# A change to a kernel

A Trainium2 kernel in raw Bass. Each change is traced through the code before it is run; then its result is given, and at the end why.

## The inputs

From the reference program:

~~~python
D_MODEL = 2048
BATCH = 1
SEQ = 256
DEPTH = 1
PLE_DIM = 256
BLK = 128
EPS = 1e-6
A_HEAD_DIM = 128
A_WIDTH = D_MODEL // 2
A_HEADS = A_WIDTH // A_HEAD_DIM
A_BRANCHES = ((128, 1), (512, 4), (2048, 16))
B_HEAD_DIM = 64
B_WIDTH = D_MODEL - A_WIDTH
B_HEADS = B_WIDTH // B_HEAD_DIM
B_GROUP = 8
B_KV_HEADS = B_HEADS // B_GROUP
B_WINDOW = 128
MIX_WIDTH = A_WIDTH + B_WIDTH
IN_COLS = 3 * A_WIDTH + B_WIDTH + 2 * B_KV_HEADS * B_HEAD_DIM
N_GROUPS = 4
EXPERTS_PER_GROUP = 8
N_EXPERTS = N_GROUPS * EXPERTS_PER_GROUP
TOP_K = 2
D_EXPERT = D_MODEL // 8
DEPTH_2 = 2
N_REC = (DEPTH_2 + 1) // 2
N_ATT = DEPTH_2 // 2
RG_WIDTH = 2048
RG_HEADS = 8
RG_BLOCK = RG_WIDTH // RG_HEADS
CONV_WIDTH = 4
RG_C = 8.0
HG_HEADS = 16
HG_DK = 128
HG_DV = 128
HG_QK = HG_HEADS * HG_DK
HG_WIDTH = HG_HEADS * HG_DV
HG_CHUNK = 64
REC_IN = 2 * RG_WIDTH + 2 * HG_QK + 2 * HG_WIDTH
REC_OUT = RG_WIDTH + HG_WIDTH
ATT_HEADS = 8
ATT_DH = 128
ATT_QK = ATT_HEADS * 2 * ATT_DH
ATT_BLOCK = 128
def setup_inputs(seed=0):
    out = dict(first_inputs(seed))
    for name, value in second_inputs(seed + 1).items():
        if name != "x":
            out[name + "_2"] = value
    return out
def setup_inputs(seed=0):
    import zlib
    import numpy as np
    out = dict(_drawn_inputs(seed))
    spreads = {}
    factors = {'g_ple': 8.0,
     'b_grp': 4.508,
     'b_exp': 3.9,
     'rec_norm_2': 7.664,
     'rg_conv_b_2': 3.224,
     'rg_b_gate_a_2': 8.0,
     'rg_b_gate_x_2': 8.0,
     'hg_out_norm_2': 8.0,
     'att_norm_2': 8.0,
     'att_q_norm_2': 8.0,
     'att_k_norm_2': 8.0,
     'att_sub_norm_2': 8.0}
    for name, (base, spread) in spreads.items():
        noise = np.random.default_rng([zlib.crc32(name.encode()), seed]).standard_normal(out[name].shape)
        drawn = base * np.exp(spread * noise) if base else spread * noise
        out[name] = __import__('jax').numpy.asarray(drawn.astype(out[name].dtype))
    for name, factor in factors.items():
        out[name] = (out[name] * factor).astype(out[name].dtype)
    return out
~~~

## The kernel

This version passes the check below. Parts that the changes do not touch are left out, as marked.

~~~python
from contextlib import ExitStack, contextmanager
import math
import numpy as np
import concourse.bass as bass
from concourse import mybir
F32 = mybir.dt.float32
F32R = mybir.dt.float32r
I32 = mybir.dt.int32
U32 = mybir.dt.uint32
ALU = mybir.AluOpType
ACT = mybir.ActivationFunctionType
AX = mybir.AxisListType
P = 128
D = 2048
T = 256
NT = T // P
KD = D // P
W = 512
UNIT_K = 2
RING = 4
UNITS = KD // UNIT_K
# ... lines 22 to 28 left out
N_GROUPS = 4
PER_GROUP = 8
N_EXPERTS = 32
D_EXPERT = 256
ROUTES = N_GROUPS + N_EXPERTS
# ... lines 34 to 67 left out
    at, n = {}, 0
    for name, a in parts.items():
        at[name] = (n, a.shape[1])
# ... lines 71 to 111 left out
def program(nc, d, tab_at, out):
    ctx = ExitStack()
    with ctx:
        def sb(name, shape, dt=F32):
            return ctx.enter_context(nc.sbuf_tensor(name, shape, dt))
        def sem(name):
            return ctx.enter_context(nc.semaphore(name))
# ... lines 119 to 121 left out
        x_hi = sb("x_hi", [P, KD, T], F32R)
        x_lo = sb("x_lo", [P, KD, T], F32R)
        y_hi = sb("y_hi", [P, KD, T], F32R)
        y_lo = sb("y_lo", [P, KD, T], F32R)
        e_hi = sb("e_hi", [P, D], F32R)
        e_lo = sb("e_lo", [P, D], F32R)
# ... lines 128 to 134 left out
        rows = sb("rows", [P, 16 + 36 + 128 * 3 + 256])
# ... lines 136 to 138 left out
        mix = ctx.enter_context(nc.psum_tensor("mix", [P, 4, W], F32))
# ... lines 140 to 142 left out
        ident = kept("ident")
        def wk(a, n):
            return work[:, a:a + n]
        def bank(b, a=0, n=W):
            return mix[:, b, a:a + n]
        vec_names = ["g_mix", "g_moe", "g_ple", "rec_norm_2", "att_norm_2", "rg_lambda_2", "rg_b_gate_a_2",
                     "rg_b_gate_x_2"]
        col = {n: cols[:, KD * i:KD * i + KD] for i, n in enumerate(vec_names)}
# ... lines 151 to 153 left out
        route_b = rows[:, 16:52]
        hg_gain = rows[:, 52:180]
        q_gain = rows[:, 180:308]
        k_gain = rows[:, 308:436]
        sub_gain = rows[:, 436:692]
        raw_ready = [sem(f"raw_ready{i}") for i in range(RING)]
        low_ready = sem("low_ready")
# ... lines 161 to 166 stand in the diff
        vecs_ready = sem("vecs_ready")
        def load_unit(sp, fl, j, sources):
# ... lines 169 to 173 left out
        def load_chunk(sp, fl, wt, row, c0, units=UNITS, n=W):
# ... lines 175 to 178 left out
        def high(act, fl, j):
# ... lines 180 to 182 left out
            act.activation(w_hi[:, slot], raw[:, slot], ACT.Copy).then_inc(high_ready, 1)
        def low(dve, fl, j):
# ... lines 185 to 187 left out
        def splits(part, eng, fl, units=UNITS, hooks=None, last=False):
            for j in range(units):
                if hooks and j in hooks:
                    hooks[j]()
                if not last or j + RING < units:
                    part(eng, fl, j + RING)
            fl.next(units)
        def chunk_done(eng, fl, units_after=0):
            eng.wait_ge(unit_used, fl.unit(-units_after) + RING)
        def chunk_ps(fl, chunks_after=0):
            return out_ps[(fl.c - 1 - chunks_after) % 2]
        def product(pe, fl, acts, units=UNITS, n=W, tiles=NT, by_channel=False, hooks=None):
# ... lines 200 to 228 left out
        x_parts = tokens_of(x_hi, x_lo)
        y_parts = tokens_of(y_hi, y_lo)
        class Norm:
# ... lines 232 to 260 stand in the diff
                act.wait_ge(norm_s["turned"], nm.turns + f + 1)
                for kk in range(2):
                    k = 2 * f + kk
                    g = {"scale": col[nm.gain][:, k:k + 1]} if nm.gain else {}
                    i = act.activation(x_hi[:, k, :], bank(f % 4, kk * T, T), ACT.Copy, **g)
                i.then_inc(norm_s["high"], 1)
        def norm_dve(dve, nm):
# ... lines 268 to 273 stand in the diff
                dve.wait_ge(norm_s["high"], nm.turns + f + 1)
                for kk in range(2):
# ... lines 276 to 282 left out
                i.then_inc(norm_s["low"], 1)
        def norm_fill(pe, nm, f):
            if f >= 4:
                pe.wait_ge(norm_s["low"], nm.turns + f - 3)
            for kk in range(2):
                for t in range(NT):
# ... lines 289 to 297 stand in the diff
                pe.wait_ge(norm_s["low"], nm.turns + KD // 2)
        FIRST_FILLS = 6
        def norm_hooks(pe, nm):
            def at_unit(j):
                if j == 1:
                    for f in range(FIRST_FILLS, KD // 2):
                        norm_fill(pe, nm, f)
                pe.wait_ge(norm_s["low"], nm.turns + j + 1)
            return {j: lambda j=j: at_unit(j) for j in range(UNITS)}
# ... lines 307 to 348 left out
        def attn_hooks(chunk, first, step_a, step_b):
            hooks = {0: first} if first else {}
            for n, p in enumerate(STEP_AT):
                for q, step in ((p, step_a), (p + 1, step_b)):
                    j = q - UNITS * (chunk - 2)
                    if 0 <= j < UNITS:
                        hooks[j] = lambda n=n, step=step, before=hooks.get(j): (before and before(), step(n))
            return hooks
# ... lines 357 to 378 left out
            def turn_probs(n):
                pe.wait_ge(s_exp, n + 1)
                if n:
                    pe.wait_ge(s_ptc, n)
                for b in range(3):
                    m = pe.transpose(bank(2, b * P, P), probs[n % 2][:, b * P:b * P + P], ident)
                m.then_inc(s_pt, 1)
# ... lines 386 to 430 left out
        def act_attn_b(act):
            def step(n):
# ... lines 433 to 438 left out
                e = act.activation(pr[:, T:SCORE], pr[:, T:SCORE], ACT.Exp, bias=nm[:, 0:1],
                                   accum_out=den[:, 0:1])
# ... lines 441 to 498 left out
        def add_to_h(dve, fl, c, last=False):
            chunk_done(dve, fl)
            hs = h[:, :, c * W:(c + 1) * W]
            dve.tensor_tensor(hs, chunk_ps(fl)[:], hs, ALU.add).then_inc(out_free, 1)
            if last:
# ... lines 504 to 511 stand in the diff
        m_off = tile2(6792, ROUTES)
# ... lines 513 to 533 left out
        m_hi, m_lo = (a[:].rearrange("p k t -> p (k t)").rearrange("p (t d) -> p t d", t=NT) for a in (y_hi, y_lo))
        m_rows = sem("moe_rows")
        m_split_hi = sem("moe_rows_high")
        r_whi = sem("route_weights_high")
# ... lines 538 to 543 stand in the diff
        r_dm = sem("route_top_shifted")
# ... lines 545 to 568 left out
        def route_dve(dve):
            dr = dve.drain
            lg, le = logits[:, :, 0:N_GROUPS], logits[:, :, N_GROUPS:ROUTES]
            idx = kept("index")
            idx_g = idx[:, 0:N_GROUPS].unsqueeze(1).to_broadcast([P, NT, N_GROUPS])
# ... lines 574 to 580 stand in the diff
                dr()
# ... lines 582 to 642 left out
            dve.tensor_scalar(bases[:, N_GROUPS:N_GROUPS + 1], ovf_f[:, 1:2], 2.0 * P, float(P), ALU.mult, ALU.add)
# ... lines 644 to 661 stand in the diff
            pe.matmul(bank(1, 0, N_GROUPS), before, g_one[:, 0, :], start=True, stop=True)
# ... lines 663 to 832 left out
        decay = small[:, 32:48]
        wait_carrier = small[:, 95:96]
        sp_t = [small[:, 48 + 16 * i:64 + 16 * i] for i in range(3)]
        c_hi, c_lo = (a[:, 0:4 * T].rearrange("p (n t) -> p n t", n=4) for a in (e_hi, e_lo))
        rg = {n: sem("rg_" + n) for n in ("x", "conv", "chigh", "clow", "silu", "gates", "rate", "exp", "sq",
                                          "root", "y", "yhigh", "ylow", "lam")}
        def pe_rg(pe, fl):
            for g in range(4):
# ... lines 841 to 843 left out
                for hh in range(2):
                    product(pe, fl, [lambda k, a=a: a[:, 2 * hh + k, :] for a in (c_hi, c_lo)], units=1,
                            by_channel=True)
        def act_rg(act, fl):
# ... lines 848 to 865 left out
            def rate_exp(g):
                act.wait_ge(rg["rate"], g + 1)
                act.activation(rg_a, rg_r, ACT.Exp, scale=-1.0)
                act.activation(rg_t, rg_r, ACT.Tanh).then_inc(rg["exp"], 1)
            def root(g):
                act.wait_ge(rg["sq"], g + 1)
                act.activation(rg_t, rg_u, ACT.Sqrt).then_inc(rg["root"], 1)
            def y_high(g):
                act.wait_ge(rg["y"], g + 1)
                act.activation(y_hi[:, bass.ds(g * 4, 4), :], rg_y, ACT.Copy).then_inc(rg["yhigh"], 1)
            recurrence = lambda g: {0: lambda: gates(g, 1), 2: lambda: rate_exp(g), 3: lambda: root(g),
                                    5: lambda: y_high(g)}
            for g in range(4):
# ... lines 879 to 881 left out
                act.activation(rg_s, by_channel(fl), ACT.Silu).then_inc(out_free, 1)
                splits(high, act, fl, units=1)
                gates(g, 0)
                splits(high, act, fl, units=1)
# ... lines 886 to 891 stand in the diff
                dve.wait_ge(rg["x"], g + 1)
# ... lines 893 to 902 left out
                dve.drain().then_inc(rg["conv"], 1)
            def conv_low(g):
                dve.wait_ge(rg["chigh"], g + 1)
                dve.tensor_tensor(c_lo, rg_c, c_hi, ALU.subtract).then_inc(rg["clow"], 1)
            def rates(g):
                dve.wait_ge(rg["gates"], g + 1)
# ... lines 909 to 912 left out
            def squares(g):
# ... lines 914 to 926 left out
            def y_low(g):
                dve.wait_ge(rg["yhigh"], g + 1)
                dve.tensor_tensor(y_lo[:, bass.ds(g * 4, 4), :], rg_y, y_hi[:, bass.ds(g * 4, 4), :],
                                  ALU.subtract).then_inc(rg["ylow"], 1)
# ... lines 931 to 961 left out
        hg = {n: sem("hg_" + n) for n in ("loads", "free", "f", "abs", "ln", "logk", "kexp", "arg", "exp",
                                          "parts", "scores", "masked", "o", "sq", "var", "root", "y", "turned",
# ... lines 964 to 972 stand in the diff
                if (p + shift) // UNITS == chunk:
                    j = p + shift - UNITS * chunk
                    hooks[j] = lambda l=l, first=hooks.get(j): (first and first(), level(l))
# ... lines 976 to 981 left out
        def pe_hg(pe, fl):
# ... lines 983 to 999 left out
            def outputs(g):
# ... lines 1001 to 1007 left out
            def turn(g):
# ... lines 1009 to 1012 left out
                m.then_inc(hg["turned"], 1)
            def group(g, last):
                at_ = TAIL_AT[last]
                tail = {at_ + SCORES_AFTER[last]: lambda: outputs(g), at_ + (5 if last else 7): lambda: turn(g)}
                if last:
                    tail[at_ + 6] = lambda: pe.wait_ge(hg["ylow"], g + 1)
                hooks = lambda chunk: hg_hooks(chunk, last, SCORES_AFTER[last], lambda l: scores(g, l), tail)
                product(pe, fl, x_parts, hooks=hooks(0))
                product(pe, fl, x_parts, hooks=hooks(1))
                if last:
# ... lines 1023 to 1029 stand in the diff
            return hg_groups(pe, fl, first, group)
        def act_hg(act, fl):
            def q_out(g):
                chunk_done(act, fl)
                act.activation(hq, by_channel(fl), ACT.Silu).then_inc(out_free, 1)
            def f_out(g):
                chunk_done(act, fl)
                act.activation(hf, by_channel(fl), ACT.Copy).then_inc(out_free, 1)
                act.drain().then_inc(hg["f"], 1)
            def v_out(g):
                chunk_done(act, fl)
                act.activation(hv_rows, chunk_ps(fl)[:], ACT.Copy).then_inc(out_free, 1)
            def s_out(g):
                chunk_done(act, fl)
                act.activation(hs_rows, chunk_ps(fl)[:], ACT.Silu).then_inc(out_free, 1)
# ... lines 1045 to 1049 left out
            def level(g, l):
# ... lines 1051 to 1053 left out
                else:
                    act.wait_ge(hg["arg"], g * (NL - 1) + l)
                    act.activation(flat(he), flat(he), ACT.Exp).then_inc(hg["exp"], 1)
            def out_squares(g):
                act.wait_ge(hg["o"], g + 1)
                for t in range(NT):
                    m = act.activation(hsq[:, t, :], bank(t), ACT.Square)
                m.then_inc(hg["sq"], 1)
            def out_root(g):
                act.wait_ge(hg["var"], g + 1)
                act.activation(h_root, h_var, ACT.Sqrt).then_inc(hg["root"], 1)
            def y_high(g):
                act.wait_ge(hg["turned"], g + 1)
                act.activation(y_hi[:, bass.ds(g * 4, 4), :], mix[:, 2:4, :].rearrange("p a (n t) -> p (a n) t", t=T),
                               ACT.Copy).then_inc(hg["yhigh"], 1)
            def group(g, last):
                at_ = TAIL_AT[last]
                others = {0: lambda: f_out(g), 1: lambda: log_part(g), 8: lambda: v_out(g), 16: lambda: s_out(g),
# ... lines 1072 to 1078 stand in the diff
                if last:
                    return hooks(2)
                splits(high, act, fl, hooks=hooks(2))
                splits(high, act, fl, hooks=hooks(3))
# ... lines 1083 to 1086 left out
        def dve_hg(dve, fl):
# ... lines 1088 to 1114 left out
            def level(g, l):
# ... lines 1116 to 1118 left out
                if l < NL - 1:
# ... lines 1120 to 1130 left out
                    q_out, q_in, k_out, k_in = (halves(a) for a in (hqp, hq, hkp, hk))
# ... lines 1132 to 1156 left out
            def out_var(g):
                dve.wait_ge(hg["sq"], g + 1)
                dve.tensor_reduce(h_ssq.rearrange("p (t n) -> p t n", t=NT), hsq.rearrange("p t (n d) -> p t n d", d=P),
                                  AX.X, ALU.add)
                dr()
                dve.tensor_scalar(h_var, h_ssq, 1.0 / P, EPS, ALU.mult, ALU.add).then_inc(hg["var"], 1)
# ... lines 1163 to 1173 left out
            def y_low(g):
                dve.wait_ge(hg["yhigh"], g + 1)
                dve.tensor_tensor(y_lo[:, bass.ds(g * 4, 4), :], mix[:, 2:4, :].rearrange("p a (n t) -> p (a n) t", t=T),
                                  y_hi[:, bass.ds(g * 4, 4), :], ALU.subtract).then_inc(hg["ylow"], 1)
# ... lines 1178 to 1215 left out
        at = {n: sem("att_" + n) for n in ("loads", "free", "lam", "lamexp", "sq", "var", "root", "rows",
                                           "turned", "copied", "scores", "read", "max", "exp", "mixed", "pturned",
                                           "pcopied", "o", "osq", "ovar", "oroot", "y", "yturned", "yhigh", "ylow",
                                           "s")}
        lam2, lam = small[:, 48:50], small[:, 50:51]
# ... lines 1221 to 1233 left out
        def pe_att(pe, fl):
# ... lines 1235 to 1251 left out
            def turn_probs(g, hh):
                pe.wait_ge(at["mixed"], g * 2 + hh + 1)
                for b in range(3):
                    m = pe.transpose(bank(2 - 2 * hh, b * P, P), t_a[hh][:, b * P:b * P + P], ident)
                m.then_inc(at["pturned"], 1)
            def outputs(g, hh):
                pe.wait_ge(at["pcopied"], g * 2 + hh + 1)
                ch = slice(hh * T, hh * T + T)
                pt, b = t_pt[hh], 3 - 2 * hh
                pe.matmul(bank(b, T, T), pt[:, 0:P], t_v[:, 0, ch], start=True, stop=False)
                pe.matmul(bank(b, T, T), pt[:, P:T], t_v[:, 1, ch], start=False, stop=True)
                pe.matmul(bank(b, 0, T), pt[:, T:SCORE], t_v[:, 0, ch], start=True, stop=True).then_inc(at["o"], 1)
            def turn_y(g, hh):
                pe.wait_ge(at["y"], g * 2 + hh + 1)
                for q in range(2):
                    for t in range(NT):
                        m = pe.transpose(bank(2 - 2 * hh, q * T + t * P, P), t_ys[hh][:, t, q * P:q * P + P], ident)
                m.then_inc(at["yturned"], 1)
            def group(g, last):
                product(pe, fl, x_parts, hooks={6: lambda: turn(g, 0)})
# ... lines 1272 to 1285 stand in the diff
            act.activation(lam2, lam2, ACT.Exp).then_inc(at["lamexp"], 1)
            def head_rows(g, n):
# ... lines 1288 to 1291 left out
                act.activation(t_sq, chunk_ps(fl)[:], ACT.Square).then_inc(out_free, 1)
# ... lines 1293 to 1296 left out
            def copy_turned(g, n):
                act.wait_ge(at["turned"], g * 2 + n + 1)
                act.activation((t_q, t_k)[n], mix[:, 2:4, :].rearrange("p a (n t) -> p (a n) t", t=T),
                               ACT.Copy).then_inc(at["copied"], 1)
            def v_out(g):
                chunk_done(act, fl)
                act.activation(t_v, chunk_ps(fl)[:], ACT.Copy).then_inc(out_free, 1)
            def s_out(g):
                chunk_done(act, fl)
                act.activation(t_s, chunk_ps(fl)[:], ACT.Silu).then_inc(out_free, 1)
                act.drain().then_inc(at["s"], 1)
            def exps(g, n):
                act.wait_ge(at["max"], g * 4 + n + 1)
                act.activation(t_p[n][:, 0:T], t_p[n][:, 0:T], ACT.Exp, bias=t_nm[n][:, 1:2],
                               accum_out=t_den[n][:, 1:2])
                act.activation(t_p[n][:, T:SCORE], t_p[n][:, T:SCORE], ACT.Exp, bias=t_nm[n][:, 0:1],
                               accum_out=t_den[n][:, 0:1]).then_inc(at["exp"], 1)
            def copy_probs(g, hh):
                act.wait_ge(at["pturned"], g * 2 + hh + 1)
                act.activation(t_pt[hh], bank(2 - 2 * hh, 0, SCORE), ACT.Copy).then_inc(at["pcopied"], 1)
            def out_squares(g, hh):
                act.wait_ge(at["o"], g * 2 + hh + 1)
                for t in range(NT):
                    act.activation(t_sq[:, t, 0:T], bank(3 - 2 * hh, t * T, T), ACT.Square,
                                   accum_out=o_ssq[hh][:, t:t + 1])
                act.drain().then_inc(at["osq"], 1)
            def out_root(g, hh):
                act.wait_ge(at["ovar"], g * 2 + hh + 1)
                act.activation(o_root[hh], o_var[hh], ACT.Sqrt).then_inc(at["oroot"], 1)
            def y_high(g, hh):
                act.wait_ge(at["yturned"], g * 2 + hh + 1)
                act.activation(y_hi[:, bass.ds(g * 4 + 2 * hh, 2), :],
                               bank(2 - 2 * hh).rearrange("p (n t) -> p n t", t=T), ACT.Copy).then_inc(at["yhigh"], 1)
            def group(g, last):
                splits(high, act, fl, hooks={0: lambda: head_rows(g, 0), 2: lambda: head_root(g, 0),
                                             7: lambda: copy_turned(g, 0)})
                splits(high, act, fl, hooks={0: lambda: head_rows(g, 1), 2: lambda: head_root(g, 1),
# ... lines 1334 to 1347 stand in the diff
            dve.wait_ge(at["loads"], 32)
# ... lines 1349 to 1353 left out
            dve.drain().then_inc(at["lam"], 1)
# ... lines 1355 to 1395 left out
            def gate_rows(g):
                dve.wait_ge(at["s"], g + 1)
                for t in range(NT):
                    v = t_s[:, t, :].rearrange("p (a d) -> p a d", d=2 * P)
                    dve.scalar_tensor_tensor(v, v, 1.0 - LAM_INIT, sub_gain.unsqueeze(1).to_broadcast([P, 2, 2 * P]),
                                             ALU.mult, ALU.mult)
            def maxima(g, n):
# ... lines 1403 to 1411 left out
            def mixed(g, hh):
# ... lines 1413 to 1424 left out
                dve.drain().then_inc(at["mixed"], 1)
            def out_var(g, hh):
                dve.wait_ge(at["osq"], g * 2 + hh + 1)
                dve.tensor_scalar(o_var[hh], o_ssq[hh], 1.0 / (2 * P), 1e-5, ALU.mult, ALU.add).then_inc(at["ovar"], 1)
            def y_rows(g, hh):
# ... lines 1430 to 1436 left out
            def y_low(g, hh):
                dve.wait_ge(at["yhigh"], g * 2 + hh + 1)
                ys = bass.ds(g * 4 + 2 * hh, 2)
                dve.tensor_tensor(y_lo[:, ys, :], bank(2 - 2 * hh).rearrange("p (n t) -> p n t", t=T), y_hi[:, ys, :],
                                  ALU.subtract).then_inc(at["ylow"], 1)
# ... lines 1442 to 1457 stand in the diff
            def group(g, last):
# ... lines 1459 to 1462 left out
            att_groups(sp, fl, lambda: load_chunk(sp, fl, w, 0, 0), group)
# ... lines 1464 to 1476 stand in the diff
                load_chunk(sp, fl, wt, row, c * W)
        fin_ready = sem("h_ready")
        fin_sum = sem("stored")
        block = ctx.enter_context(nc.Block())
# ... lines 1481 to 1487 stand in the diff
                sp.dma_start(vrows[16 * i:16 * i + 16, 0, :], d[n].rearrange("a (k p) -> (a k) p", p=P)).then_inc(
# ... lines 1489 to 1519 left out
        def _(pool):
            pool.dma_start(sinks, d["sinks"][0].partition_broadcast(P)).then_inc(row_loads, 16)
            pool.dma_start(route_b[:, 0:N_GROUPS], d["b_grp"][0].partition_broadcast(P)).then_inc(row_loads, 16)
# ... lines 1523 to 1526 left out
                pool.dma_start(dst, d[n][0].partition_broadcast(P)).then_inc(row_loads, 16)
# ... lines 1528 to 1533 stand in the diff
            pool.wait_ge(region_free, 1)
            pool.dma_start(gain_row, d["g_moe"][0].partition_broadcast(P)).then_inc(moe_loads, 16)
            with nc.allow_non_contiguous_dma(reason="router weights have short rows"):
                pool.dma_start(route_raw[:, :, 0:N_GROUPS],
# ... lines 1538 to 1543 stand in the diff
            pool.wait_ge(hg["free"], 1)
# ... lines 1545 to 1554 left out
        @block.tensor
# ... lines 1556 to 1566 stand in the diff
                for j in range(UNITS):
# ... lines 1568 to 1582 left out
            step_a, step_b = pe_attn_a(pe), pe_attn_b(pe)
            for n, (name, _) in enumerate(W_IN):
# ... lines 1585 to 1599 stand in the diff
                moe_pe(pe, fl, g)
            with fl.optional(pe, flag, MOE_UNITS, MOE_CHUNKS):
                moe_pe(pe, fl, N_GROUPS)
            norm_pe(pe, norms["ple"])
# ... lines 1604 to 1615 left out
            sum_pe(pe, fl, {6: lambda: pe.wait_ge(rg["ylow"], 4)})
            sum_pe(pe, fl, pe_hg(pe, fl))
            norm_pe(pe, norms["att"], fills=FIRST_FILLS)
            sum_pe(pe, fl, pe_att(pe, fl))
# ... lines 1620 to 1631 stand in the diff
                if name == "kvb":
                    for g in range(2):
                        lo_, hi_ = g * B_DIM, (g + 1) * B_DIM
                        act.activation(kb[lo_:hi_, g, :], chunk_ps(fl)[lo_:hi_, 0, 0:T], ACT.Copy)
# ... lines 1636 to 1641 left out
                act.activation(dst, src, ACT.Copy).then_inc(p1_copied, 1)
                act.drain().then_inc(out_free, 1)
            step_a, step_b = act_attn_a(act), act_attn_b(act)
            for n in range(len(W_IN)):
                first = (lambda n=n: proj_out(W_IN[n - 1][0])) if n else None
                splits(high, act, fl, hooks=attn_hooks(n, first, step_a, step_b))
                if n == 1:
# ... lines 1649 to 1665 stand in the diff
            for b in range(4):
# ... lines 1667 to 1673 left out
            act.activation(pt_hi, bank(0).rearrange("p (n t) -> p n t", t=T), ACT.Copy).then_inc(pt_high, 1)
# ... lines 1675 to 1684 left out
            for c in range(D // W):
                splits(high, act, fl, units=1)
                pp_out(c)
            for c in range(D // W):
# ... lines 1689 to 1698 stand in the diff
            norm_act(act, norms["att"])
            sum_act(act, fl, act_att(act, fl), last=True)
        @block.vector
        def _(dve):
            fl = Flow()
            dve.nop().then_inc(low_ready, RING)
# ... lines 1705 to 1734 stand in the diff
            for b in range(4):
# ... lines 1736 to 1743 left out
            dve.tensor_tensor(pt_lo, bank(0).rearrange("p (n t) -> p n t", t=T), pt_hi, ALU.subtract).then_inc(pt_low, 1)
# ... lines 1745 to 1752 left out
            for c in range(D // W):
                splits(low, dve, fl, hooks={0: lambda c=c: gate_out(c - 1)} if c else None)
            gate_out(D // W - 1)
            norm_stats_dve(dve, norms["final"])
            dve.wait_ge(norm_s["scale"], norms["final"].n + 1)
# ... lines 1758 to 1785 stand in the diff
            sum_dve(dve, fl, head)
            sum_dve(dve, fl, dve_hg(dve, fl))
            dve.drain().then_inc(at["free"], 1)
            norm_dve(dve, norms["att"])
# ... lines 1790 to 1807 left out
~~~

## The check

Each version is built for the chip and then run in the instruction-level simulator with its race detector on. The run must end, and the outputs must be finite and agree with the reference within bounds. A version can fail by a data race, a semaphore race, a deadlock, NaN or inf, wrong values, a read of memory that it has not written, or a refusal by the build. The simulator fills memory that was never written with NaN and refuses most reads of bytes that still belong to an earlier tile. The race detector takes semaphore waits and drains, with what follows from them, as order. Queue order serves between TensorE's matmuls and transposes, except in the row-tile case below; on another engine it does not order a compute instruction's write after an earlier compute instruction's read, whatever the distance. It also counts as data races, when nothing orders them, two engines on one PSUM bank and 32-partition quadrant, reads included; two matmuls from different row tiles of one tiling mode into one bank and quadrant; and two Pool instructions in which different Q7 cores both read or both write the same 16 partitions, the cores being counted from each operand's start partition. A wait on an engine's compute instruction covers its earlier compute instructions. Most reads of SBUF or PSUM bytes last written under another tensor's name are refused, padding included.

## Change 1, to the kernel above

~~~diff
--- before.py
+++ after.py
@@ -161,6 +161,7 @@
         high_ready = sem("high_ready")
         unit_used = sem("unit_used")
         out_free = sem("out_free")
+        x_loaded = sem("x_loaded")
         start_loads = sem("start_loads")
         row_loads = sem("row_loads")
         vecs_turned = sem("vecs_turned")
@@ -232,29 +233,32 @@
             def __init__(self, gain, squares, norms_before, rows_before, turns_before):
                 self.gain, self.squares = gain, squares
                 self.n, self.rows, self.turns = norms_before, rows_before, (turns_before or 0) * (KD // 2)
-        norms = {"mix": Norm("g_mix", 4096, 0, 0, 0), "moe": Norm(None, 9216, 1, None, 1),
-                 "ple": Norm("g_ple", 8704, 2, 1, 2), "final": Norm(None, 8704, 3, None, None),
-                 "rec": Norm("rec_norm_2", 8704, 4, 2, 3), "att": Norm("att_norm_2", 4096, 5, 3, 4)}
+        norms = {"mix": Norm("g_mix", 4096, 0, 0, 0), "moe": Norm("g_moe", 9216, 1, 1, 1),
+                 "ple": Norm("g_ple", 8704, 2, 2, 2), "final": Norm(None, 8704, 3, None, None),
+                 "rec": Norm("rec_norm_2", 8704, 4, 3, 3), "att": Norm("att_norm_2", 4096, 5, 4, 4)}
         norm_s = {n: sem(f"norm_{n}") for n in ("h", "sums", "var", "root", "scale", "rows0", "rows1", "turned", "high",
                                            "low")}
         sum_sq, var, root, scale = (small[:, 2 * i:2 * i + 2] for i in range(4))
         xn = wk(0, NT * D).rearrange("p (t d) -> p t d", t=NT)
         def norm_stats_act(act, nm):
             act.wait_ge(norm_s["h"], nm.n + 1)
-            for t in range(NT):
-                act.activation(wk(nm.squares, D), h[:, t, :], ACT.Square, accum_out=sum_sq[:, t:t + 1])
-                act.drain()
+            act.activation(wk(nm.squares, D), h[:, 0, :], ACT.Square, accum_out=sum_sq[:, 0:1])
             act.drain().then_inc(norm_s["sums"], 1)
             act.wait_ge(norm_s["var"], nm.n + 1)
             act.activation(root, var, ACT.Sqrt).then_inc(norm_s["root"], 1)
         def norm_stats_dve(dve, nm):
             dve.drain().then_inc(norm_s["h"], 1)
+            dve.tensor_tensor_reduce(xn[:, 1, :], h[:, 1, :], h[:, 1, :], 1.0, 0.0, ALU.mult, ALU.add,
+                                     accum_out=sum_sq[:, 1:2])
+            dve.drain()
             dve.wait_ge(norm_s["sums"], nm.n + 1)
             dve.tensor_scalar(var, sum_sq, 1.0 / D, EPS, ALU.mult, ALU.add).then_inc(norm_s["var"], 1)
             dve.wait_ge(norm_s["root"], nm.n + 1)
             dve.reciprocal(scale, root).then_inc(norm_s["scale"], 1)
         def norm_act(act, nm):
             norm_stats_act(act, nm)
+            norm_rows_act(act, nm)
+        def norm_rows_act(act, nm):
             act.wait_ge(norm_s["scale"], nm.n + 1)
             act.activation(xn[:, 0, :], h[:, 0, :], ACT.Copy, scale=scale[:, 0:1]).then_inc(norm_s["rows0"], 1)
             for f in range(KD // 2):
@@ -268,6 +272,7 @@
             norm_stats_dve(dve, nm)
             dve.wait_ge(norm_s["scale"], nm.n + 1)
             dve.tensor_scalar(xn[:, 1, :], h[:, 1, :], scale[:, 1:2], None, ALU.mult).then_inc(norm_s["rows1"], 1)
+            dve.wait_ge(vecs_ready, 1)
             norm_low(dve, nm)
         def norm_low(dve, nm):
             for f in range(KD // 2):
@@ -289,9 +294,9 @@
                     k = 2 * f + kk
                     i = pe.transpose(bank(f % 4, kk * T + t * P, P), xn[:, t, k * P:k * P + P], ident)
             i.then_inc(norm_s["turned"], 1)
-        def norm_pe(pe, nm, rows=None, fills=KD // 2):
-            for rows_of in [rows] if rows else [norm_s["rows0"], norm_s["rows1"]]:
-                pe.wait_ge(rows_of, (nm.rows or 0) + 1)
+        def norm_pe(pe, nm, fills=KD // 2):
+            for rows_of in (norm_s["rows0"], norm_s["rows1"]):
+                pe.wait_ge(rows_of, nm.rows + 1)
             for f in range(fills):
                 norm_fill(pe, nm, f)
             if fills == KD // 2:
@@ -504,8 +509,8 @@
                 dve.drain().then_inc(fin_ready, 1)
         gain_row = wk(4096, D)
         route_raw = wk(6144, KD * ROUTES).rearrange("p (k n) -> p k n", n=ROUTES)
-        route_hi = e_hi[:, 0:KD * ROUTES].rearrange("p (k n) -> p k n", n=ROUTES)
-        route_lo = e_lo[:, 0:KD * ROUTES].rearrange("p (k n) -> p k n", n=ROUTES)
+        route_hi, route_lo = (a[:].rearrange("p (k n) -> p k n", n=P) for a in (e_hi, e_lo))
+        logits_t = wk(11264, T)[0:ROUTES, :]
         def tile2(a, n):
             return wk(a, NT * n).rearrange("p (t n) -> p t n", t=NT)
         logits = tile2(6720, ROUTES)
@@ -538,6 +543,10 @@
         r_wlo = sem("route_weights_low")
         moe_loads = sem("moe_loads")
         region_free = sem("attention_memory_free")
+        m_split_lo = sem("moe_rows_low")
+        e_cleared = sem("route_padding_cleared")
+        r_by_route = sem("route_logits_by_route")
+        r_copied = sem("route_logits_copied")
         r_out = sem("route_logits")
         r_gsub = sem("route_group_shifted")
         r_gexp = sem("route_group_exp")
@@ -574,7 +583,7 @@
             idx_e = idx.unsqueeze(1).to_broadcast([P, NT, N_EXPERTS])
             dve.wait_ge(r_out, 1)
             for t in range(NT):
-                dve.tensor_tensor(logits[:, t, :], bank(0, 64 * t, ROUTES), route_b, ALU.add)
+                dve.tensor_tensor(logits[:, t, :], bank(2, 64 * t, ROUTES), route_b, ALU.add)
             dr()
             def first_max(values, n, top, hit, cnd, at, one, idx_ap):
                 dve.tensor_reduce(top, values, AX.X, ALU.max)
@@ -644,18 +653,33 @@
             dve.memset(bases[:, N_GROUPS + 1:], 16.0 * P)
             dve.tensor_copy(ovf[:], ovf_f)
             dve.drain().then_inc(r_done, 1)
+        def route_high(act):
+            act.wait_ge(e_cleared, 1)
+            act.wait_ge(moe_loads, 48)
+            act.activation(route_hi[:, :, 0:ROUTES], route_raw, ACT.Copy).then_inc(r_whi, 1)
+        def route_low(dve):
+            dve.wait_ge(r_whi, 1)
+            dve.tensor_tensor(route_lo[:, :, 0:ROUTES], route_raw, route_hi[:, :, 0:ROUTES],
+                              ALU.subtract).then_inc(r_wlo, 1)
         def route_act(act):
+            act.wait_ge(r_by_route, 1)
+            act.activation(logits_t, bank(0, 0, T)[0:ROUTES, :], ACT.Copy).then_inc(r_copied, 1)
+            act.wait_ge(m_rows, 1)
+            act.activation(m_hi, xn, ACT.Copy).then_inc(m_split_hi, 1)
             act.wait_ge(r_gsub, 1)
             act.activation(g_exp, g_exp, ACT.Exp).then_inc(r_gexp, 1)
             act.wait_ge(r_dm, 1)
             act.activation(e2, dm, ACT.Exp).then_inc(r_de, 1)
         def route_pe(pe):
             pe.wait_ge(r_wlo, 1)
+            for k in range(KD):
+                for q, (lhs, rhs) in enumerate(((route_hi, x_hi), (route_hi, x_lo), (route_lo, x_hi))):
+                    m = pe.matmul(bank(0, 0, T), lhs[:, k, :], rhs[:, k, :], start=k == 0 and q == 0,
+                                  stop=k == KD - 1 and q == 2)
+            m.then_inc(r_by_route, 1)
+            pe.wait_ge(r_copied, 1)
             for t in range(NT):
-                for k in range(KD):
-                    for q, (lhs, rhs) in enumerate(((x_hi, route_hi), (x_hi, route_lo), (x_lo, route_hi))):
-                        m = pe.matmul(bank(0, 64 * t, ROUTES), lhs[:, k, t * P:t * P + P], rhs[:, k, :],
-                                      start=k == 0 and q == 0, stop=k == KD - 1 and q == 2)
+                m = pe.transpose(bank(2, 64 * t, ROUTES), logits_t[:, t * P:(t + 1) * P], ident[0:ROUTES, 0:ROUTES])
             m.then_inc(r_out, 1)
             pe.wait_ge(r_one, 1)
             before, ones = kept("before"), kept("ones")
@@ -886,6 +910,33 @@
             return recurrence(3)
         def by_channel(fl):
             return chunk_ps(fl)[:].rearrange("p a (b t) -> p (a b) t", t=T)
+        def rg_lambda(act):
+            act.activation(sp_t[0], col["rg_lambda_2"], ACT.Abs)
+            act.drain()
+            act.activation(sp_t[0], sp_t[0], ACT.Exp, scale=-1.0).then_inc(rg["lam"], 1)
+        def rg_decay(dve):
+            dve.wait_ge(rg["lam"], 1)
+            x_, z_, s_ = sp_t
+            dve.tensor_scalar(z_, x_, 2.0, None, ALU.add)
+            dve.drain()
+            dve.reciprocal(s_, z_)
+            dve.drain()
+            dve.tensor_tensor(z_, x_, s_, ALU.mult)
+            dve.drain()
+            dve.tensor_tensor(x_, z_, z_, ALU.mult)
+            dve.memset(s_, 1.0 / 17)
+            dve.drain()
+            for n in range(15, 0, -2):
+                dve.tensor_tensor(s_, s_, x_, ALU.mult)
+                dve.drain()
+                dve.tensor_scalar(s_, s_, 1.0 / n, None, ALU.add)
+                dve.drain()
+            dve.tensor_tensor(s_, s_, z_, ALU.mult)
+            dve.tensor_scalar(x_, col["rg_lambda_2"], -1.0, 0.0, ALU.mult, ALU.max)
+            dve.drain()
+            dve.scalar_tensor_tensor(s_, s_, 2.0, x_, ALU.mult, ALU.add)
+            dve.drain()
+            dve.tensor_scalar(decay, s_, 8.0, None, ALU.mult)
         def dve_rg(dve, fl):
             dve.memset(rg_x[:, :, 0:PAD], 0.0)
             def conv(g):
@@ -964,9 +1015,9 @@
                                           "yhigh", "ylow")}
         h_ssq, h_var, h_root, h_scale = (small[:, 16 + 8 * i:24 + 8 * i] for i in range(4))
         NL = len(LEVELS) + 2
-        LEVEL_AT = {False: tuple(range(2, 20, 2)), True: (2, 3, 5, 6, 8, 9, 11, 12, 14)}
+        LEVEL_AT = {False: tuple(range(3, 21, 2)), True: (2, 3, 5, 6, 8, 9, 11, 12, 14)}
         SCORES_AFTER = {False: 2, True: 1}
-        TAIL_AT = {False: 20, True: 16}
+        TAIL_AT = {False: 21, True: 16}
         def hg_hooks(chunk, last, shift, level, others):
             hooks = {p - UNITS * chunk: f for p, f in others.items() if p // UNITS == chunk}
             for l, p in enumerate(LEVEL_AT[last]):
@@ -1023,7 +1074,6 @@
                     return hooks(2)
                 product(pe, fl, x_parts, by_channel=True, hooks=hooks(2))
                 product(pe, fl, x_parts, by_channel=True, hooks=hooks(3))
-                pe.wait_ge(hg["ylow"], g + 1)
             def first():
                 for _ in range(2):
                     product(pe, fl, x_parts, by_channel=True)
@@ -1072,7 +1122,7 @@
                           at_ + 2: lambda: out_squares(g), at_ + 3: lambda: out_root(g),
                           at_ + (6 if last else 7): lambda: y_high(g)}
                 if not last:
-                    others[24] = lambda: q_out(g)
+                    others[24] = lambda: (q_out(g), out_root(g))
                 hooks = lambda chunk: hg_hooks(chunk, last, 0, lambda l: level(g, l), others)
                 splits(high, act, fl, hooks=hooks(0))
                 splits(high, act, fl, hooks=hooks(1))
@@ -1272,14 +1322,12 @@
                 product(pe, fl, x_parts, hooks={6: lambda: turn(g, 1)})
                 product(pe, fl, x_parts, hooks={1: lambda: scores(g, 0), 2: lambda: scores(g, 1),
                                                 4: lambda: scores(g, 2), 5: lambda: scores(g, 3)})
-                tail = {1: lambda: turn_probs(g, 0), 2: lambda: outputs(g, 0), 3: lambda: turn_probs(g, 1),
-                        4: lambda: outputs(g, 1), 5: lambda: turn_y(g, 0), 7: lambda: turn_y(g, 1)}
+                tail = {1: lambda: turn_probs(g, 0), 2: lambda: (outputs(g, 0), turn_probs(g, 1)),
+                        3: lambda: outputs(g, 1)}
                 if last:
-                    tail[6] = lambda: (turn_y(g, 1), pe.wait_ge(at["ylow"], g * 2 + 2))
-                    del tail[7]
-                    return tail
-                product(pe, fl, x_parts, hooks=tail)
-                pe.wait_ge(at["ylow"], g * 2 + 2)
+                    return {**tail, 5: lambda: turn_y(g, 0),
+                            6: lambda: (turn_y(g, 1), pe.wait_ge(at["ylow"], g * 2 + 2))}
+                product(pe, fl, x_parts, hooks={**tail, 6: lambda: turn_y(g, 0), 7: lambda: turn_y(g, 1)})
             return att_groups(pe, fl, lambda: product(pe, fl, x_parts, hooks=norm_hooks(pe, norms["att"])), group)
         def act_att(act, fl):
             act.wait_ge(at["lam"], 1)
@@ -1334,14 +1382,12 @@
                                              7: lambda: copy_turned(g, 1)})
                 splits(high, act, fl, hooks={0: lambda: v_out(g), 3: lambda: exps(g, 0), 4: lambda: exps(g, 1),
                                              6: lambda: exps(g, 2), 7: lambda: exps(g, 3)})
-                tail = {0: lambda: s_out(g), 2: lambda: copy_probs(g, 0), 3: lambda: out_squares(g, 0),
-                        4: lambda: (copy_probs(g, 1), out_root(g, 0)), 5: lambda: out_squares(g, 1),
-                        6: lambda: (y_high(g, 0), out_root(g, 1))}
+                tail = {0: lambda: s_out(g), 1: lambda: copy_probs(g, 0),
+                        2: lambda: (copy_probs(g, 1), out_squares(g, 0)), 3: lambda: out_squares(g, 1),
+                        4: lambda: (out_root(g, 0), out_root(g, 1))}
                 if last:
-                    tail[6] = lambda: (y_high(g, 0), out_root(g, 1), y_high(g, 1))
-                    return tail
-                splits(high, act, fl, hooks=tail)
-                y_high(g, 1)
+                    return {**tail, 6: lambda: (y_high(g, 0), y_high(g, 1))}
+                splits(high, act, fl, hooks={**tail, 6: lambda: y_high(g, 0), 7: lambda: y_high(g, 1)})
             return att_groups(act, fl, lambda: splits(high, act, fl), group)
         def dve_att(dve, fl):
             dr = dve.drain
@@ -1442,16 +1488,13 @@
             def group(g, last):
                 splits(low, dve, fl, hooks={1: lambda: head_scale(g, 0), 3: lambda: head_norm(g, 0)})
                 splits(low, dve, fl, hooks={1: lambda: head_scale(g, 1), 3: lambda: head_norm(g, 1)})
-                splits(low, dve, fl, hooks={2: lambda: maxima(g, 0), 3: lambda: maxima(g, 1),
-                                            5: lambda: maxima(g, 2), 6: lambda: maxima(g, 3)})
-                tail = {0: lambda: mixed(g, 0), 1: lambda: gate_rows(g), 2: lambda: mixed(g, 1),
-                        4: lambda: (out_var(g, 0), y_rows(g, 0)),
-                        6: lambda: (out_var(g, 1), y_rows(g, 1), y_low(g, 0))}
+                splits(low, dve, fl, hooks={2: lambda: maxima(g, 0), 3: lambda: maxima(g, 1), 5: lambda: maxima(g, 2),
+                                            6: lambda: maxima(g, 3), 7: lambda: mixed(g, 0)})
+                tail = {0: lambda: mixed(g, 1), 1: lambda: gate_rows(g),
+                        4: lambda: (out_var(g, 0), out_var(g, 1), y_rows(g, 0), y_rows(g, 1))}
                 if last:
-                    tail[6] = lambda: (out_var(g, 1), y_rows(g, 1), y_low(g, 0), y_low(g, 1))
-                    return tail
-                splits(low, dve, fl, hooks=tail)
-                y_low(g, 1)
+                    return {**tail, 6: lambda: (y_low(g, 0), y_low(g, 1))}
+                splits(low, dve, fl, hooks={**tail, 6: lambda: y_low(g, 0), 7: lambda: y_low(g, 1)})
             return att_groups(dve, fl, lambda: splits(low, dve, fl), group)
         def sp_att(sp, fl):
             w = d["att_w_in_2"][0]
@@ -1464,13 +1507,15 @@
         def sum_pe(pe, fl, head=None):
             for c in range(D // W):
                 product(pe, fl, y_parts, hooks=None if c else head)
-        def sum_act(act, fl, head=None, last=False):
+        def sum_act(act, fl, head=None, second=None, last=False):
             for c in range(D // W):
-                splits(high, act, fl, hooks=None if c else head, last=last and c == D // W - 1)
-        def sum_dve(dve, fl, head=None, last=False):
+                splits(high, act, fl, hooks={0: head, 1: second}.get(c), last=last and c == D // W - 1)
+        def sum_dve(dve, fl, head=None, second=None, last=False):
             for c in range(D // W):
-                splits(low, dve, fl, last=last and c == D // W - 1,
-                       hooks={0: lambda: add_to_h(dve, fl, c - 1, last)} if c else head)
+                hooks = {0: lambda: add_to_h(dve, fl, c - 1, last)} if c else head
+                if c == 1 and second:
+                    hooks = {**hooks, **second}
+                splits(low, dve, fl, last=last and c == D // W - 1, hooks=hooks)
             add_to_h(dve, fl, D // W - 1, last)
         def sum_sp(sp, fl, wt, row):
             for c in range(D // W):
@@ -1481,7 +1526,8 @@
         @block.sync
         def _(sp):
             fl = Flow()
-            sp.dma_start(h[:], d["x"][0].rearrange("(t p) n -> p t n", p=P)).then_inc(start_loads, 16)
+            for t in range(NT):
+                sp.dma_start(h[:, t, :], d["x"][0, t * P:(t + 1) * P, :]).then_inc(x_loaded, 16)
             sp.dma_start(keep[:], d["tables"][:, 0:keep_n]).then_inc(start_loads, 16)
             vrows = wk(9000, 2 * P).rearrange("p (a b) -> p a b", a=2)
             for i, n in enumerate(vec_names):
@@ -1528,6 +1574,9 @@
             a = tab_at["delta"][0]
             pool.wait_ge(vecs_turned, 1)
             pool.dma_start(bias_tabs, d["tables"][:, a:a + 3 * SCORE]).then_inc(row_loads, 16)
+            pool.memset(e_hi[:].bitcast(F32), 0.0)
+            pool.memset(e_lo[:].bitcast(F32), 0.0)
+            pool.drain().then_inc(e_cleared, 1)
             pool.wait_ge(p1_copied, PROJ["kvb"])
             pool.dma_start(kb[B_DIM:P, 0, :], kb[0:B_DIM, 0, :]).then_inc(keys_doubled, 16)
             pool.dma_start(kb[0:B_DIM, 1, :], kb[B_DIM:P, 1, :]).then_inc(keys_doubled, 16)
@@ -1538,6 +1587,8 @@
                                d["w_grp"][0].rearrange("(k p) g -> p k g", p=P)).then_inc(moe_loads, 16)
                 pool.dma_start(route_raw[:, :, N_GROUPS:],
                                d["w_exp"][0].rearrange("(k p) g e -> p k (g e)", p=P)).then_inc(moe_loads, 16)
+            pool.wait_ge(m_split_hi, 1)
+            pool.tensor_tensor(m_lo, xn, m_hi, ALU.subtract).then_inc(m_split_lo, 1)
             pool.wait_ge(moe_memory_free, 1)
             pool.dma_start(p_rows, d["p"][0, 0].rearrange("(t p) n -> p t n", p=P)).then_inc(ple_loads, 16)
             pool.dma_start(final_gain, d["g_final"].partition_broadcast(P)).then_inc(ple_loads, 16)
@@ -1556,11 +1607,11 @@
         def _(pe):
             fl = Flow()
             pe.nop().then_inc(unit_used, RING)
-            pe.wait_ge(start_loads, 16 * 12)
+            pe.wait_ge(start_loads, 16 * 11)
             pe.transpose(bank(3, 0, P), vrows2[:, 0, :], ident)
             pe.transpose(bank(3, P, 80), vrows2[0:80, 1, :], ident[0:80, 0:80]).then_inc(vecs_turned, 1)
             pe.wait_ge(vecs_ready, 1)
-            norm_pe(pe, norms["mix"], fills=FIRST_FILLS)
+            norm_pe(pe, norms["mix"])
             def keys_and_values():
                 ps = out_ps[fl.c % 2]
                 pe.wait_ge(out_free, fl.chunk() + 1)
@@ -1585,15 +1636,15 @@
                 if name == "kvb":
                     keys_and_values()
                 else:
-                    hooks = attn_hooks(n, None, step_a, step_b) if n else norm_hooks(pe, norms["mix"])
-                    product(pe, fl, x_parts, by_channel=name[0] != "v", hooks=hooks)
+                    product(pe, fl, x_parts, by_channel=name[0] != "v", hooks=attn_hooks(n, None, step_a, step_b))
             attn_rest(step_a, step_b)
             pe.wait_ge(s_ol, KD)
             sum_pe(pe, fl)
-            norm_pe(pe, norms["moe"], rows=m_rows)
+            norm_pe(pe, norms["moe"])
             route_pe(pe)
             pe.wait_ge(r_done, 1)
             flag = pe.value_load(ovf[0:1, 0:1], min_val=0, max_val=1)
+            pe.wait_ge(m_split_lo, 1)
             for f in range(8):
                 gather_pe(pe, 0, f)
             with fl.loop(pe, N_GROUPS, MOE_UNITS, MOE_CHUNKS) as g:
@@ -1620,12 +1671,13 @@
         @block.scalar
         def _(act):
             fl = Flow()
+            norm_stats_act(act, norms["mix"])
             act.wait_ge(vecs_turned, 1)
             act.activation(cols[:], bank(3, 0, 208), ACT.Copy)
             act.drain().then_inc(vecs_ready, 1)
+            norm_rows_act(act, norms["mix"])
             for j in range(RING):
                 high(act, fl, j)
-            norm_act(act, norms["mix"])
             def proj_out(name):
                 chunk_done(act, fl)
                 half = int(name[-1]) if name[-1].isdigit() else 0
@@ -1649,17 +1701,8 @@
                     act.wait_ge(row_loads, 16 * 8)
             proj_out(W_IN[-1][0])
             attn_rest(step_a, step_b)
-            sum_act(act, fl)
-            act.wait_ge(moe_loads, 48)
-            act.activation(route_hi, route_raw, ACT.Copy).then_inc(r_whi, 1)
-            nm = norms["moe"]
-            norm_stats_act(act, nm)
-            act.wait_ge(m_rows, 1)
-            act.activation(m_hi, xn, ACT.Copy).then_inc(m_split_hi, 1)
-            for f in range(KD // 2):
-                act.wait_ge(norm_s["turned"], nm.turns + f + 1)
-                act.activation(x_hi[:, 2 * f:2 * f + 2, :], bank(f % 4).rearrange("p (n t) -> p n t", t=T),
-                               ACT.Copy).then_inc(norm_s["high"], 1)
+            sum_act(act, fl, head={2: lambda: rg_lambda(act)}, second={4: lambda: route_high(act)})
+            norm_act(act, norms["moe"])
             route_act(act)
             act.wait_ge(r_done, 1)
             flag = act.value_load(ovf[0:1, 0:1], min_val=0, max_val=1)
@@ -1689,10 +1732,6 @@
                 splits(high, act, fl, hooks={0: lambda c=c: sig_out(c - 1)} if c else None)
             sig_out(D // W - 1)
             norm_stats_act(act, norms["final"])
-            act.wait_ge(vecs_ready, 1)
-            act.activation(sp_t[0], col["rg_lambda_2"], ACT.Abs)
-            act.drain()
-            act.activation(sp_t[0], sp_t[0], ACT.Exp, scale=-1.0).then_inc(rg["lam"], 1)
             norm_act(act, norms["rec"])
             sum_act(act, fl, act_rg(act, fl))
             sum_act(act, fl, act_hg(act, fl))
@@ -1705,30 +1744,21 @@
             dve.nop().then_inc(out_free, 2)
             dve.nop().then_inc(hid_lo, 1)
             dve.nop().then_inc(sc_add, 1)
-            dve.wait_ge(start_loads, 16 * 12)
-            dve.wait_ge(vecs_ready, 1)
+            dve.wait_ge(x_loaded, 32)
+            norm_dve(dve, norms["mix"])
             for j in range(RING):
                 low(dve, fl, j)
-            norm_dve(dve, norms["mix"])
             dve.wait_ge(row_loads, 16 * 8)
             step_a, step_b = dve_attn_a(dve), dve_attn_b(dve)
             for n in range(len(W_IN)):
                 splits(low, dve, fl, hooks=attn_hooks(n, None, step_a, step_b))
             attn_rest(step_a, step_b)
             dve.drain().then_inc(region_free, 1)
-            sum_dve(dve, fl)
-            dve.wait_ge(moe_loads, 48)
-            dve.wait_ge(r_whi, 1)
-            dve.tensor_tensor(route_lo, route_raw, route_hi, ALU.subtract).then_inc(r_wlo, 1)
-            nm = norms["moe"]
-            norm_stats_dve(dve, nm)
-            dve.wait_ge(norm_s["scale"], nm.n + 1)
+            sum_dve(dve, fl, head={4: lambda: rg_decay(dve)}, second={5: lambda: route_low(dve)})
+            norm_dve(dve, norms["moe"])
             for t in range(NT):
                 dve.scalar_tensor_tensor(xn[:, t, :], h[:, t, :], scale[:, t:t + 1], gain_row, ALU.mult, ALU.mult)
             dve.drain().then_inc(m_rows, 1)
-            dve.wait_ge(m_split_hi, 1)
-            dve.tensor_tensor(m_lo, xn, m_hi, ALU.subtract)
-            norm_low(dve, nm)
             route_dve(dve)
             flag = dve.value_load(ovf[0:1, 0:1], min_val=0, max_val=1)
             select_dve(dve, 0)
@@ -1758,28 +1788,6 @@
             dve.wait_ge(ple_loads, 32)
             for t in range(NT):
                 dve.scalar_tensor_tensor(h[:, t, :], h[:, t, :], scale[:, t:t + 1], final_gain, ALU.mult, ALU.mult)
-            dve.wait_ge(rg["lam"], 1)
-            x_, z_, s_ = sp_t
-            dve.tensor_scalar(z_, x_, 2.0, None, ALU.add)
-            dve.drain()
-            dve.reciprocal(s_, z_)
-            dve.drain()
-            dve.tensor_tensor(z_, x_, s_, ALU.mult)
-            dve.drain()
-            dve.tensor_tensor(x_, z_, z_, ALU.mult)
-            dve.memset(s_, 1.0 / 17)
-            dve.drain()
-            for n in range(15, 0, -2):
-                dve.tensor_tensor(s_, s_, x_, ALU.mult)
-                dve.drain()
-                dve.tensor_scalar(s_, s_, 1.0 / n, None, ALU.add)
-                dve.drain()
-            dve.tensor_tensor(s_, s_, z_, ALU.mult)
-            dve.tensor_scalar(x_, col["rg_lambda_2"], -1.0, 0.0, ALU.mult, ALU.max)
-            dve.drain()
-            dve.scalar_tensor_tensor(s_, s_, 2.0, x_, ALU.mult, ALU.add)
-            dve.drain()
-            dve.tensor_scalar(decay, s_, 8.0, None, ALU.mult)
             norm_dve(dve, norms["rec"])
             head = dve_rg(dve, fl)
             dve.drain().then_inc(hg["free"], 1)
~~~

### Trace

**Step 1. Hunks in order.**
- `x_loaded`: new semaphore.
- `Norm` table: moe gets gain `g_moe` and rows 1; ple, rec, att get rows 2, 3, 4.
- `norm_stats_*`: the second tile's square sum moves to DVE, writing `xn[:, 1, :]` and `sum_sq[:, 1:2]`.
- `norm_act` is split; `norm_dve` waits `vecs_ready`; `norm_pe` loses `rows`.
- `route_hi/lo` become 16x128 views of `e_hi/e_lo`; `logits_t` is work 11264..11519 on 36 partitions.
- Logits are computed by route in bank 0, copied, then transposed into bank 2.
- `rg_lambda`/`rg_decay` and `route_high`/`route_low` become hooks of the first sum.
- hg: level positions 3..19, tail 21, one `ylow` wait gone.
- att: tail rearranged, one `ylow` wait gone.
- Start: `h` by two DMAs, `start_loads` 12 to 11; Pool clears `e_hi/e_lo` and computes `m_lo`.

**Step 2. Start-up.** The two `h` loads give `x_loaded` 32 and DVE waits for the full 32, so all 32 engine increments have landed. `start_loads` loses one DMA, and 12 becomes 11. ACT reads `h` after `norm_s["h"]`, which follows DVE's wait. PE loads bank 3, ACT copies it to `cols` and drains into `vecs_ready`; PE waits that before `norm_fill`, whose f=3 writes bank 3. DVE no longer waits `start_loads`, but `vecs_ready` follows `vecs_turned`, which follows it. Is there a cycle? ACT needs only DVE's "h" and "var" before the vector copy, and DVE waits `vecs_ready` after `rows1`. None exists.

**Step 3. The new DVE square sum.** `dve.drain().then_inc(norm_s["h"], 1)` precedes it, so `h` is complete. Does `sum_sq[:, 1:2]` race with the previous norm's read by `var`? DVE then waited `root`, which ACT raised after `var`; the read is covered. A drain stands between the accumulator and the `var` read; the Trainium skill says that the VectorE pipeline flush does not make a same-engine read-after-write safe. The later write of `xn[:, 1, :]` follows that drain as well.

The scratch write now precedes the wait on ACT. For moe and att, `add_to_h` has just waited for the last unit on PE, and each `low` follows its `high`, so earlier PE and ACT accesses are covered. For final, is `final_gain` inside work 2048..4095? Its DMA starts at `moe_memory_free`; its place is not printed, but if it were there the ple norm, which writes all of `xn` in the passing kernel, would already conflict with it. The operands of `tensor_tensor_reduce` are SBUF, same partitions.

**Step 4. Counts.** `rows0` and `rows1` rise once each in mix, moe, ple, rec, att: waits 1, 2, 3, 4, 5. "final" raises neither. "turned", "high", "low" still rise 8 per norm, moe base 8, ple 16. These agree.

**Step 5. Moe rows.** DVE writes `xn` after `norm_low`, which waited `high` for all f; `high` follows `turned`, so the transposes have finished reading. `gain_row` lost its direct `moe_loads` wait on DVE. `route_low` waits `r_whi`, raised by ACT after `moe_loads` 48, so the DMA is covered transitively.

**Step 6. Router.** `route_hi` is 16 x 128 = 2048 = D elements. Pool zeroes both tensors under their own names and drains into `e_cleared`; ACT waits it, DVE follows through `r_whi`, PE through `r_wlo`. Whether attention uses `e_hi` is in left-out lines. The product gives [128, 256] fp32, 1 KiB in bank 0; the norm's last wait, `low` at base + 8, freed the banks. ACT copies partitions 0..35, then PE waits `r_copied`. Each transpose takes [36, 128] with a 36x36 identity to [128, 36] at columns 0 and 64 of bank 2. DVE reads bank 2 after `r_out`. Next PE waits `r_one` and writes bank 1. Bank order holds.

**Step 7. Pool's `m_lo`.** Pool waits `m_split_hi`, raised after ACT waited `m_rows`; this covers `xn` and `m_hi`. PE waits `m_split_lo` before `gather_pe`. Could DVE overwrite `xn` while Pool reads it? DVE goes on to `route_dve` and `select_dve(dve, 0)` without that semaphore. The printed route tiles start at 6720; the destination of `select_dve` is left out. This remains a residue without a printed conflict. Pool touches no PSUM here.

**Step 8. Decay hooks.** ACT at unit 2 raises `rg["lam"]`; DVE waits it at unit 4. ACT at unit 2 needs only units whose low parts were already issued, so no cycle arises. `small[:, 48:64]` is written after ACT waited for sum units, which PE starts after `s_ol`; DVE's attention is behind that. `decay`, `small[:, 32:48]`, must now survive MoE and ple. The printed owners of that range are `h_root` and `h_scale`, both later than the recurrence; other owners are not printed. `second` reaches chunk 1 only, merging keys 0 and 5 on DVE. ACT at key 4 waits for loads that depend on `region_free`, given before the sum.

**Step 9. hg.** The nine levels sit at 3, 5, ..., 19; PE scores at 5..21; outputs at 23; turn at 28. On ACT `at_ + 3` is 24, and `others[24]` would overwrite `out_root`; the new value `(q_out(g), out_root(g))` keeps both. `out_squares` at 23 waits for PE's hook at 23, which needs, among other things, weights issued four units earlier. DVE's group table is left out. With the `ylow` wait gone, can the next group's scores overwrite banks 2 and 3? If scores wait on DVE's level parts, as the semaphore name `hg["parts"]` suggests, that wait covers the earlier `y_low`; those lines are not printed.

**Step 10. att.** PE: 1 `turn_probs` 0 into bank 2; 2 `outputs` 0 into bank 3 then `turn_probs` 1 into bank 0; 3 `outputs` 1 into bank 1. DVE's `mixed(g, 0)` at 7 follows all maxima, so PE's wait on `mixed` covers their reads of all score banks. ACT 1 copies head 0, ACT 2 copies head 1 and squares bank 3, ACT 3 squares bank 1. DVE 4 issues both variances, then both `y_rows`; ACT 4 gives both roots. No wait points backwards.

Is a scale buffer shared between the two `y_rows`? `oroot` 2g+2 no longer covers `y_rows(g, 0)`, since `out_var(g, 1)` now comes earlier. The buffers `o_ssq`, `o_var`, `o_root` are indexed by head; the body is left out.

`turn_y` writes banks 2 and 0, whose ACT readers were waited through `pcopied`. In the last group units 6 and 7 use channels 12..15, guarded by `ylow` at hook 6. Otherwise the next `turn` at unit 6 should follow DVE's normalised rows, issued after `y_low`.

**Step 11. Weighing.** No printed line gives a certain fault. Ranked by meeting order, the residues are `e_hi` use in attention, `small` across MoE, Pool's `xn` read beside `select_dve`, and the shared scale in `y_rows`; a fault there would be a race or wrong values. The riskiest new access is Pool's write of `m_lo`, whose consumer is closed by `pe.wait_ge(m_split_lo, 1)`. The forecast is a pass.

Verdict before the run: it passes the check (chance of passing: 72 in 100).

### Result

The version passed the check.

## Why change 1 passed

A near version deadlocked:

~~~text
DeadlockException: Deadlock detected!
simulate(): machine quiescent with 22 timeline(s) still parked — deadlock:
  Core 0: DVE waits for ACT, ACT waits for PE, PE waits for DVE.
  The program has branches, so an instruction said to be still to come may never run.
  Core 0: DVE is stuck at I-22340 (Reciprocal, kernel.py:1215): hg_root (Sem207) is 0 and must be >= 1.
~~~

From that version to this one:

~~~diff
--- before.py
+++ after.py
@@ -1123,5 +1123,5 @@
                           at_ + (6 if last else 7): lambda: y_high(g)}
                 if not last:
-                    others[24] = lambda: q_out(g)
+                    others[24] = lambda: (q_out(g), out_root(g))
                 hooks = lambda chunk: hg_hooks(chunk, last, 0, lambda l: level(g, l), others)
                 splits(high, act, fl, hooks=hooks(0))
~~~

The change moves `TAIL_AT[False]` from 20 to 21. In ACT's `group`, `at_ + 3: lambda: out_root(g)` therefore moves from key 23 to key 24, which `others[24]` assigns just below. In the old kernel the keys were apart, 23 and 24. Now a plain `others[24] = lambda: q_out(g)` replaces the dictionary entry, and `out_root(g)` is never emitted for any group but the last.

The near version has that line. Its message says DVE is stuck at a Reciprocal because `hg_root` is 0 and must be at least 1. The only printed increment of that semaphore is in `out_root`: `act.activation(h_root, h_var, ACT.Sqrt).then_inc(hg["root"], 1)`. DVE therefore cannot finish the rows. Likely PE then stands at `turn`, and ACT at `y_high`, which closes the reported cycle; the message names no line for these two.

The line that keeps this version right is `others[24] = lambda: (q_out(g), out_root(g))`, which emits both. In the last group `at_ + 3` is 19 and key 24 is not assigned, so nothing collides there. The rule comes from the code: a Python dictionary keeps one value per key.

On a chip. No chip run of this version is shown, and a pass in the simulator leaves that open.

The trace in hindsight. The forecast was right. Step 9 decided it: 21 + 3 is 24, "`others[24]` would overwrite `out_root`", and the tuple keeps both; the near run confirms it. 

Step 9 rested on a guess for the dropped `ylow` wait ("as the semaphore name `hg["parts"]` suggests"), and step 10 for the same wait in attention ("should follow"). Steps 3, 6, 7, 8 and 10 left open the place of `final_gain`, `e_hi` in attention, `small` across MoE, `select_dve` beside Pool's `xn` read, and the scale in `y_rows`. The pass settles these for the check, though not by which unprinted line. Step 11 ranked Pool's `m_lo` write as riskiest and left key 24 out.

To carry over. When a change shifts a schedule offset that forms keys of a hook dictionary, recompute every key for each case and look for a later assignment to the same key: unless it keeps the old step, it drops that step, and a semaphore which only that step raised is then waited on for ever.
